# A change to a kernel

A Trainium2 kernel in raw Bass for eight cores. Each change is traced through the code before it is run; then its result is given, and at the end why.

## The inputs

From the reference program:

~~~python
D_MODEL = 1024
BATCH = 8
SEQ = 2048
DEPTH = 1
DA_HEADS = 4
DA_HEAD_DIM = 64
DA_V_DIM = 2 * DA_HEAD_DIM
RET_HEADS = 4
RET_QK_DIM = 64
RET_V_DIM = 128
RET_CHUNK = 128
Q_BLOCK = 128
D_FF = 2816
ROPE_THETA = 10000.0
EPS = 1e-6
N_MOD = 9
DA_QK_W = DA_HEADS * 2 * DA_HEAD_DIM
DA_V_W = DA_HEADS * DA_V_DIM
RET_QK_W = RET_HEADS * RET_QK_DIM
RET_V_W = RET_HEADS * RET_V_DIM
IN_SPLITS = (DA_QK_W, DA_QK_W, DA_V_W, RET_QK_W, RET_QK_W, RET_V_W, RET_V_W, D_MODEL, D_MODEL)
IN_WIDTH = 2 * DA_QK_W + DA_V_W + 2 * RET_QK_W + 2 * RET_V_W + 2 * D_MODEL
def setup_inputs(seed: int = 0) -> dict:
    key = jax.random.key(seed)
    ks = jax.random.split(key, 32)
    f32 = jnp.float32
    L = DEPTH
    D = D_MODEL
    def nrm(k, shape, scale):
        return jax.random.normal(k, shape, f32) * scale
    def gain(k, shape):
        return 1.0 + 0.05 * jax.random.normal(k, shape, f32)
    base_logit = jnp.log(2.0 ** (5.0 + jnp.arange(RET_HEADS, dtype=f32)) - 1.0)
    offset = jax.random.randint(ks[2], (BATCH, 1), 0, 1024, dtype=jnp.int32)
    positions = jnp.arange(SEQ, dtype=jnp.int32)[None, :] + offset
    return {
        'x': nrm(ks[0], (BATCH, SEQ, D), 1.0),
        'c': nrm(ks[1], (BATCH, D), 1.0),
        'positions': positions,
        'w_ada': nrm(ks[3], (L, D, N_MOD * D), D ** -0.5),
        'b_ada': nrm(ks[4], (L, N_MOD * D), 0.02),
        'norm_ffn1': gain(ks[5], (L, D)),
        'ffn1_w1': nrm(ks[6], (L, D, D_FF), D ** -0.5),
        'ffn1_w3': nrm(ks[7], (L, D, D_FF), D ** -0.5),
        'ffn1_w2': nrm(ks[8], (L, D_FF, D), D_FF ** -0.5),
        'norm_mix': gain(ks[9], (L, D)),
        'w_in': nrm(ks[10], (L, D, IN_WIDTH), D ** -0.5),
        'b_merge': nrm(ks[11], (L, 2, D), 0.02),
        'da_q_gain': gain(ks[12], (L, DA_HEAD_DIM)),
        'da_k_gain': gain(ks[13], (L, DA_HEAD_DIM)),
        'da_lambda_q1': nrm(ks[14], (L, DA_HEAD_DIM), 0.1),
        'da_lambda_k1': nrm(ks[15], (L, DA_HEAD_DIM), 0.1),
        'da_lambda_q2': nrm(ks[16], (L, DA_HEAD_DIM), 0.1),
        'da_lambda_k2': nrm(ks[17], (L, DA_HEAD_DIM), 0.1),
        'da_subln': gain(ks[18], (L, DA_V_DIM)),
        'ret_decay_f': base_logit[None] + nrm(ks[19], (L, RET_HEADS), 0.1),
        'ret_decay_b': base_logit[None] + nrm(ks[20], (L, RET_HEADS), 0.1),
        'ret_norm': gain(ks[21], (L, RET_V_DIM)),
        'w_branch_a': nrm(ks[22], (L, DA_V_W, D), DA_V_W ** -0.5),
        'w_branch_r': nrm(ks[23], (L, RET_V_W, D), RET_V_W ** -0.5),
        'w_out': nrm(ks[24], (L, D, D), D ** -0.5),
        'norm_ffn2': gain(ks[25], (L, D)),
        'ffn2_w1': nrm(ks[26], (L, D, D_FF), D ** -0.5),
        'ffn2_w3': nrm(ks[27], (L, D, D_FF), D ** -0.5),
        'ffn2_w2': nrm(ks[28], (L, D_FF, D), D_FF ** -0.5),
    }
~~~

## The kernel

This version passes the check below. Parts that the changes do not touch are left out, as marked.

~~~python
import math
import numpy as np
import concourse.bass as bass
import concourse.mybir as mybir
from concourse.bass_utils import run_bass_kernel_spmd
F32 = mybir.dt.float32
BF16 = mybir.dt.bfloat16
I32 = mybir.dt.int32
AF = mybir.ActivationFunctionType
ALU = mybir.AluOpType
AX = mybir.AxisListType
D = 1024
S = 2048
NB = 8
DFF = 2816
NCH = D // 128
NFC = DFF // 128
NT = S // 128
EPS = 1e-6
INW = 5120
LAM_INIT = 0.8 - 0.6 * math.exp(-0.3 * 0)
PI_LO = 3.1415925
TWO_PI = 2.0 * math.pi
CW1 = 6.28125
CW2 = TWO_PI - 6.28125
DSIZE = {F32: 4, BF16: 2, I32: 4}
class Sig:
    def __init__(self, nc, name, table):
        self.sem = nc.alloc_semaphore(name)
        self.n = 0
        self.now = {}
        self.known = table.get(name)
    def up(self, key=None, by=1):
        self.n += by
        self.now[key] = self.n
        return by
    def at(self, key):
        return 1 if self.known is None else self.known[key]
def write_program(nc, table):
    sigs = {}
    def sig(name):
        sigs[name] = Sig(nc, name, table)
        return sigs[name]
    def din(name, shape, dt=F32):
        return nc.dram_tensor(name, list(shape), dt, kind="ExternalInput").ap()
    x_d = din("xT", [D, S])
    out_d = nc.dram_tensor("outT", [D, S], F32, kind="ExternalOutput").ap()
# ... lines 48 to 67 left out
    arena = nc.alloc_sbuf_tensor('arena', [128, 207 * 256], F32)
    pp = [nc.alloc_psum_tensor('pp%d' % i, [128, 1024], F32) for i in range(4)]
    def view(off, dtype, shape, parts=128):
        n = math.prod(shape)
        es = DSIZE[dtype]
        assert off % 4 == 0 and off + n * es <= 207 * 1024, (off, shape)
        ap = arena.bitcast(dtype)[0:parts, off // es: off // es + n]
        if len(shape) == 2:
            ap = ap.rearrange("p (a b) -> p a b", a=shape[0])
        elif len(shape) == 3:
            ap = ap.rearrange("p (a b c) -> p a b c", a=shape[0], b=shape[1])
        elif len(shape) == 4:
            ap = ap.rearrange("p (a b c d) -> p a b c d", a=shape[0], b=shape[1], c=shape[2])
        return ap
    def ps(i, a=0, b=512):
        return pp[i // 2][:, (i % 2) * 512 + a:(i % 2) * 512 + b]
    def ps_bf4(i):
        base = (i % 2) * 1024
        return pp[i // 2].bitcast(BF16)[:, base:base + 512]
    def chunk(n):
        return slice(n * 128, (n + 1) * 128)
    K = 1024
    OFF_CONST = 64 * K
    OFF_FREE = 70 * K
    XT = view(0, F32, [NCH, S])
    at = [OFF_CONST]
    def const(dtype, shape):
        v = view(at[0], dtype, shape)
        at[0] += math.prod(shape) * DSIZE[dtype]
        return v
    ONESF = const(F32, [128]); IDB = const(BF16, [128])
    MOD = const(F32, [72]); BADA = const(F32, [72]); GAINS = const(F32, [24])
    CT = const(F32, [NCH]); SC = const(F32, [NCH])
    NA = const(F32, [24]); HG = const(F32, [24]); EPSC = const(F32, [1])
    BLKF = const(F32, [128]); RMB = const(BF16, [128]); INV = const(F32, [2]); SGN = const(F32, [1])
    GQK = const(F32, [2]); GSUB = const(F32, [1]); GRC = const(F32, [1]); DEC = const(F32, [12])
    BM = const(F32, [16]); LGN = const(F32, [12]); LG = const(F32, [12])
    ET = const(F32, [128]); DG = const(F32, [128]); XE = const(F32, [2, 128]); JV = const(F32, [2])
    GAM = const(F32, [4]); ZET = const(F32, [8])
    NLAM = const(F32, [1]); LTMP = const(F32, [8])
    assert at[0] <= OFF_FREE
    ADP = [view(OFF_FREE + 16 * K + i * 4 * K, F32, [1024]) for i in range(11)]
    ADP += [view(OFF_FREE + 84 * K + i * 4 * K, F32, [1024]) for i in range(5)]
    ACCA = [view(OFF_FREE + 122 * K + i * 4 * K, F32, [1024]) for i in range(2)]
    ADS = [view(OFF_FREE + 126 * K + i * 4 * K, F32, [1024]) for i in range(2)]
    HTG = view(OFF_FREE, BF16, [NCH, 1024])
    GT = view(OFF_FREE + 16 * K, BF16, [NFC, 1024])
# ... lines 115 to 117 left out
    O_SCR = OFF_FREE + 106 * K
    SL = [view(O_SCR + i * 2 * K, F32, [512]) for i in range(2)]
    FSQ = [view(O_SCR + 4 * K + i * 2 * K, F32, [512]) for i in range(2)]
    FRS = [view(O_SCR + 8 * K + i * 2 * K, F32, [512]) for i in range(2)]
    FTM = [view(O_SCR + 12 * K + i * 2 * K, F32, [512]) for i in range(2)]
    O_RT = OFF_FREE + 32 * K
    O_RQ = OFF_FREE + 48 * K
    O_OA = O_RQ + 25088
    O_Y = O_OA + 16 * K
    O_W = O_Y + 16 * K
    O_SC = O_W + 12 * K
    HT = view(OFF_FREE, BF16, [NCH, S])
    OAT = view(O_OA, BF16, [4, S])
    YT = view(O_Y, BF16, [4, S])
    WS = [view(O_W + i * 4 * K, BF16, [NCH, 256]) for i in range(3)]
    LQK = view(O_RQ, F32, [256]); PRD = view(O_RQ + K, F32, [128])
    POSI = view(O_RQ, I32, [S]); POSF = view(O_RQ + 8 * K, F32, [S])
    KI = view(O_RQ + 16 * K, I32, [S]); WM = view(O_RQ + 16 * K, F32, [S])
    COS = view(O_RT, F32, [S]); SIN = view(O_RT + 8 * K, F32, [S])
# ... lines 137 to 140 left out
    QT = view(O_Y, BF16, [2, S])
# ... lines 142 to 146 left out
    KT = view(O_RQ + 8 * K, BF16, [2, S])
    VA = view(O_RQ + 16 * K, BF16, [NT, 2, 130])
    PT = view(O_RQ, BF16, [3, 2, 512])
    ACS = view(O_SC, F32, [8, 129])
    T1e = view(O_SC + 5 * K, F32, [4, 128]); Oe = view(O_SC + 7 * K, F32, [4, 128]); ONe = view(O_SC + 9 * K, BF16, [4, 128])
    RC = view(O_SC + 10 * K, F32, [4, 2]); RL = view(O_SC + 10 * K + 32, F32, [4]); RSE = view(O_SC + 10 * K + 64, F32, [4])
    RQT = view(O_Y, BF16, [2, S]); RKT = view(O_Y + 8 * K, BF16, [2, S])
    VR = view(O_RQ, BF16, [NT, 512]); SG = view(O_SC, BF16, [NT, 512]); RB = view(O_RT, BF16, [NT, 4, 128])
    MK = view(O_RQ + 16 * K, F32, [2, 2, 128]); XI = view(O_RQ + 18 * K, F32, [2, 2, 128])
    ST = [view(O_RQ + (20 + 2 * i) * K, F32, [4, 128]) for i in range(2)]
    JR = view(O_RQ + 20 * K, F32, [4, 128]); YG = view(O_RQ + 22 * K, BF16, [2, 4, 128])
    SSR = view(O_RQ + 24 * K, F32, [2, 4]); RSR = view(O_RQ + 24 * K + 64, F32, [2, 4])
    O_PQ = O_SC + 16 * K
    KZ = view(O_PQ, BF16, [2, 8, 64]); PR = view(O_PQ, BF16, [2, 2, 256])
    QX = [view(O_W + (6 + 2 * i) * K, BF16, [2, 2, 2, 128]) for i in range(2)]
    MG = view(O_RT, BF16, [NCH, S])
    MWA = [view(O_W + i * 6 * K, BF16, [NCH, 128]) for i in range(2)]
    MWR = [view(O_W + i * 6 * K + 2 * K, BF16, [NCH, 128]) for i in range(2)]
    MBA = [view(O_W + i * 6 * K + 4 * K, BF16, [4, 128]) for i in range(2)]
    MBR = [view(O_W + i * 6 * K + 5 * K, BF16, [4, 128]) for i in range(2)]
    SA = [view(O_SC + i * 2 * K, F32, [512]) for i in range(2)]
    SR = [view(O_SC + 4 * K + i * 2 * K, F32, [512]) for i in range(2)]
    M1 = [view(O_SC + 8 * K + i * 2 * K, F32, [512]) for i in range(2)]
    M2 = [view(O_SC + 12 * K + i * 2 * K, F32, [512]) for i in range(2)]
    WO = [view(O_W + i * 4 * K, BF16, [NCH, 256]) for i in range(2)]
    class Scr:
        def __init__(self, off, ntok):
            self.SQ = view(off, F32, [ntok])
            self.RS = view(off + 4 * ntok, F32, [ntok])
            self.TM = [view(off + 8 * ntok + i * 4 * ntok, F32, [ntok]) for i in range(2)]
    m_scr = Scr(O_SC, 512)
    CON, CONB, CON2 = sig('const_loaded'), sig('constb_loaded'), sig('const2_loaded')
    WAL = [[sig('wada_loaded%d_%d' % (g, k)) for k in range(NCH)] for g in range(2)]
    WSTL = [sig('wada_staged%d' % i) for i in range(2)]
    XL = [[sig('x_loaded%d_%d' % (h, c)) for c in range(NCH)] for h in range(2)]
    W13L = [sig('w13_loaded%d' % i) for i in range(3)]
    W2L = [sig('w2_loaded%d' % i) for i in range(2)]
    LQL, POL = sig('lqk_loaded'), sig('pos_loaded')
    WSL = [sig('win_loaded%d' % i) for i in range(3)]
    MWL = [sig('mw_loaded%d' % i) for i in range(2)]
    WOL = [sig('wout_loaded%d' % i) for i in range(2)]
    OST = sig('out_stored')
    SIC, ADA, EPC, MODS = sig('silu_c'), sig('ada_mm'), sig('eps_set'), sig('mod_step')
    ADV = sig('ada_scaled')
    FAD = sig('ffn_norm_add')
    NSQ, NSS = sig('norm_square'), sig('norm_sum')
    NAD = sig('norm_add_mix')
    NLN, NRS, NMU, HTD = sig('norm_ln'), sig('norm_rs'), sig('norm_mult'), sig('norm_ht')
    UPA, UPB, SIL, GLU, DWN, RES = (sig('up_a'), sig('up_b'), sig('silu'), sig('glu'), sig('down'), sig('residual'))
    LAMD, LAMA, ROD, ROA = sig('lam_dve'), sig('lam_act'), sig('rope_dve'), sig('rope_act')
    ZMM, ZSQ, ZSS, ZLN, ZRS, ZQN, ZCP = (sig('z_mm'), sig('z_square'), sig('z_sum'), sig('z_ln'), sig('z_rs'),
# ... lines 198 to 200 left out
    MSD = sig('qz_va_set')
    VMM, VCA, VCD, GCA = sig('v_mm'), sig('v_copied_act'), sig('v_copied_dve'), sig('gate_silu')
    SMM, EXP, PVM = sig('score_mm'), sig('exp'), sig('pv_mm')
    ACD, EPD, EPA = sig('acc_copied'), sig('epi_dve'), sig('epi_act')
    OTP, OCD = sig('o_transposed'), sig('o_copied')
    RSD, RSA = sig('ret_setup_dve'), sig('ret_setup_act')
    RTK, RKZ, RKV, RSC, RRB = (sig('ret_kt'), sig('ret_kz'), sig('ret_kv'), sig('ret_state'), sig('ret_state_bf'))
    RSM, RMK, RQX, RPV = sig('ret_score'), sig('ret_masked'), sig('ret_qx'), sig('ret_pv')
    RQZ = sig('ret_qx_zero')
    RSQ, RRD, RLN, RRS = sig('ret_square'), sig('ret_reduce'), sig('ret_ln'), sig('ret_rs')
    RYG, RTR, RYT = sig('ret_gated'), sig('ret_transposed'), sig('ret_done')
    MGA, MGB, MGC, MGD = sig('mg_a'), sig('mg_b'), sig('mg_ga'), sig('mg_gr')
    MSA, MSR, MM1, MM2, MMG = sig('mg_sa'), sig('mg_sr'), sig('mg_m1'), sig('mg_m2'), sig('merged')
    WOM = sig('wout_mm')
    def block_of(w_d, i, shape):
        return w_d[i * 128:(i + 1) * 128, :].rearrange("p (c n) -> p c n", c=shape)
    def win_block(c0, w):
        return win_d[c0 * D:(c0 + w) * D].rearrange("(p c n) -> p c n", p=128, c=NCH)
    x_v = x_d.rearrange("(c p) s -> p c s", p=128)
    o_v = out_d.rearrange("(c p) s -> p c s", p=128)
    w1_d, w3_d, w2_d = (f1w1_d, f2w1_d), (f1w3_d, f2w3_d), (f1w2_d, f2w2_d)
    def tok(g):
        return slice(g * 512, (g + 1) * 512)
    def sp_prologue(sp):
# ... lines 225 to 237 left out
    def sp_ada(sp):
        for i in range(2 * NCH, 9 * NCH):
            g, k = i // NCH, i % NCH
            if i >= 2 * NCH + 2:
                sp.wait_ge(ADV.sem, ADV.at(((i - 2) // NCH, (i - 2) % NCH)))
            elif i == 2 * NCH:
                sp.wait_ge(ADA.sem, ADA.at(1))
            sp.dma_start(out=ADS[i % 2], in_=wada_d[i * 128:(i + 1) * 128, :]).then_inc(
                WSTL[i % 2].sem, WSTL[i % 2].up((g, k), 16))
    def act_x_loads(act):
        for c in range(NCH):
            act.dma_start(out=XT[:, c, 0:1024], in_=x_v[:, c, 0:1024]).then_inc(XL[0][c].sem, XL[0][c].up('in', 16))
    def pool_prologue(pool):
        pool.dma_start(out=IDB, in_=ident_d).then_inc(CONB.sem, CONB.up('all', 16))
        pool.dma_start(out=RMB, in_=rmat_d).then_inc(CONB.sem, CONB.up('all', 16))
    def act_prologue(act):
        act.wait_ge(CON.sem, CON.at('all'))
        act.activation(out=SC, in_=CT, func=AF.Silu).then_inc(SIC.sem, SIC.up('silu'))
# ... lines 256 to 275 left out
    def ada_ps(g):
        return ps(5, 0, 8) if g == 1 else ps(7, 0, 8)
    def pe_ada(pe, g):
        pe.wait_ge(ADV.sem, ADV.at((g, NCH - 1)))
        acc = ACCA[g] if g < 2 else ACCA[0]
        for j in range(8):
            mm = pe.matmul(ada_ps(g)[:, j:j + 1], lhsT=acc[:, j * 128:(j + 1) * 128], rhs=ONESF[:, 0:1],
                           start=True, stop=True)
        mm.then_inc(ADA.sem, ADA.up(g))
# ... lines 285 to 301 left out
    ADA_PLACES = ([(0, 'u', i) for i in range(1, 2 * NFC, 2)] + [(0, 'd', i) for i in range(2 * NCH) if i % 5 != 4]
                  + [(1, 'u', i) for i in range(0, 2 * NFC - 2, 2)])
    assert len(ADA_PLACES) == 7 * NCH
    ADA_TERM = {place: (2 + i // NCH, i % NCH) for i, place in enumerate(ADA_PLACES)}
    ADA_SUM = {(tg, kind, i + 2): g for (tg, kind, i), (g, k) in ADA_TERM.items() if k == NCH - 1}
    def dve_ada(dve, place):
        if place in ADA_SUM:
            dve_mod(dve, ADA_SUM[place])
        if place in ADA_TERM:
            dve_ada_term(dve, *ADA_TERM[place])
# ... lines 312 to 326 left out
    def act_norm_scale(act, u, n, dst):
        for c in range(NCH):
            act.wait_ge(NMU.sem, NMU.at((u, c)))
            act.activation(out=dst(c), in_=u_tm(u, c), func=AF.Identity, scale=NA[:, n * 8 + c:n * 8 + c + 1],
                           bias=MOD[:, 3 * n * 8 + c:3 * n * 8 + c + 1]).then_inc(HTD.sem, HTD.up((u, c)))
    def u_tm(u, c):
        return m_scr.TM[c % 2]
    def add_squares(eng, u, scr):
        for c in range(1, NCH):
            eng.wait_ge(NSQ.sem, NSQ.at((u, c)))
            if c >= 2:
                eng.wait_ge(NAD.sem, NAD.at((u, c - 1)))
            eng.tensor_tensor(out=scr.SQ, in0=scr.SQ, in1=scr.TM[c % 2], op=ALU.add).then_inc(
                NAD.sem, NAD.up((u, c)))
    def pe_norm(pe, u, ng, scr):
        pe.wait_ge(NAD.sem, NAD.at((u, NCH - 1)))
        for i in range(ng):
            pe.matmul(ps(6 + i % 2), lhsT=ONESF, rhs=scr.SQ[:, i * 512:(i + 1) * 512], start=True,
                      stop=True).then_inc(NSS.sem, NSS.up((u, i)))
    def dve_norm_mult(dve, u, g0, ng, scr):
        dve.wait_ge(NRS.sem, NRS.at((u, ng - 1)))
        for c in range(NCH):
            if c >= 2:
                dve.wait_ge(HTD.sem, HTD.at((u, c - 2)))
            dve.tensor_tensor(out=scr.TM[c % 2], in0=XT[:, c, g0 * 512:(g0 + ng) * 512], in1=scr.RS,
                              op=ALU.mult).then_inc(NMU.sem, NMU.up((u, c)))
    def x_ready(eng, n, g, c):
        if n == 0:
            eng.wait_ge(XL[g // 2][c].sem, XL[g // 2][c].at('in'))
        else:
            eng.wait_ge(RES.sem, RES.at((1, c, g)))
    def act_square(act, n, g, c):
        x_ready(act, n, g, c)
        if c:
            if c >= 3:
                act.wait_ge(FAD.sem, FAD.at((n, g, c - 2)))
            elif g % 2:
                act.wait_ge(FAD.sem, FAD.at((n, g - 1, NCH - 1)))
        dst = FSQ[g % 2] if c == 0 else FTM[c % 2]
        act.activation(out=dst, in_=XT[:, c, tok(g)], func=AF.Square).then_inc(NSQ.sem, NSQ.up(((n, g), c)))
    def dve_square_add(dve, n, g, c):
        dve.wait_ge(NSQ.sem, NSQ.at(((n, g), c)))
        if c >= 2:
            dve.wait_ge(FAD.sem, FAD.at((n, g, c - 1)))
        dve.tensor_tensor(out=FSQ[g % 2], in0=FSQ[g % 2], in1=FTM[c % 2], op=ALU.add).then_inc(
            FAD.sem, FAD.up((n, g, c)))
    def pe_square_sum(pe, n, g):
        pe.wait_ge(FAD.sem, FAD.at((n, g, NCH - 1)))
        if g % 2:
            pe.wait_ge(NLN.sem, NLN.at(((n, g - 1), 0)))
        pe.matmul(ps(6), lhsT=ONESF, rhs=FSQ[g % 2], start=True, stop=True).then_inc(NSS.sem, NSS.up(((n, g), 0)))
    def act_rs(act, n, g):
        act.wait_ge(NSS.sem, NSS.at(((n, g), 0)))
        if g >= 2:
            act.wait_ge(NMU.sem, NMU.at(((n, g - 2), NCH - 1)))
        act.activation(out=FRS[g % 2], in_=ps(6), func=AF.Ln, scale=1.0 / D, bias=EPSC).then_inc(
            NLN.sem, NLN.up(((n, g), 0)))
        act.wait_ge(NLN.sem, NLN.at(((n, g), 0)))
        act.activation(out=FRS[g % 2], in_=FRS[g % 2], func=AF.Exp, scale=-0.5).then_inc(
            NRS.sem, NRS.up(((n, g), 0)))
    def dve_normed(dve, n, g, c):
        i = (g % 2) * NCH + c
        if c == 0:
            dve.wait_ge(NRS.sem, NRS.at(((n, g), 0)))
            dve.wait_ge(FAD.sem, FAD.at((n, g | 1, NCH - 1)))
        if i >= 2:
            pg, pc = (g, c - 2) if c >= 2 else (g - 1, NCH - 2 + c)
            dve.wait_ge(HTD.sem, HTD.at(((n, pg), pc)))
        dve.tensor_tensor(out=FTM[c % 2], in0=XT[:, c, tok(g)], in1=FRS[g % 2], op=ALU.mult).then_inc(
            NMU.sem, NMU.up(((n, g), c)))
    def act_modulate(act, n, g, c):
        act.wait_ge(NMU.sem, NMU.at(((n, g), c)))
        act.activation(out=HTG[:, c, (g % 2) * 512:(g % 2 + 1) * 512], in_=FTM[c % 2], func=AF.Identity,
                       scale=NA[:, n * 8 + c:n * 8 + c + 1],
                       bias=MOD[:, 3 * n * 8 + c:3 * n * 8 + c + 1]).then_inc(HTD.sem, HTD.up(((n, g), c)))
    def pool_ffn(pool, n):
        i = n // 2
        for tg in range(2):
            for j in range(11):
                sl = j % 3
                if j >= 3:
                    pool.wait_ge(UPB.sem, UPB.at((n, tg, (j - 3) * 2 + 1, 1)))
                elif tg:
                    pool.wait_ge(UPB.sem, UPB.at((n, 0, (9 + sl if sl < 2 else 8) * 2 + 1, 1)))
                elif n:
                    pool.wait_ge(RES.sem, RES.at((1, NCH - 1, 3)))
                elif j == 1:
                    pool.wait_ge(WAL[1][4].sem, WAL[1][4].at('in'))
                for dst, src in ((W1s[sl], w1_d[i]), (W3s[sl], w3_d[i])):
                    pool.dma_start(out=dst, in_=block_of(src, j, NCH)).then_inc(
                        W13L[sl].sem, W13L[sl].up((n, tg, j), 16))
            for j in range(4):
                sl = j % 2
                if j >= 2:
                    pool.wait_ge(DWN.sem, DWN.at((n, tg, (j - 2) * 2 + 1, 1)))
                elif tg:
                    pool.wait_ge(DWN.sem, DWN.at((n, 0, (j + 2) * 2 + 1, 1)))
                elif n == 0:
                    pool.wait_ge(ADV.sem, ADV.at((1, NCH - 1)))
                for a, b in ((0, 6), (6, 11), (11, 17), (17, 22)):
                    pool.dma_start(out=W2s[sl][:, a:b, :], in_=block_of(w2_d[i], j, NFC)[:, a:b, :]).then_inc(
                        W2L[sl].sem, W2L[sl].up((n, tg, j), 16))
    def pe_ffn(pe, n):
# ... lines 430 to 436 left out
        for tg in range(2):
            for m in range(2 * NFC):
# ... lines 439 to 444 left out
                if m >= 2:
                    pe.wait_ge(GLU.sem, GLU.at((n, tg, f - 1, half)))
                elif tg:
                    pe.wait_ge(GLU.sem, GLU.at((n, 0, NFC - 1, half)))
                for k in range(NCH):
# ... lines 450 to 479 left out
    def act_ffn(act, n):
# ... lines 481 to 493 left out
        for tg in range(2):
            for m in range(2 * NFC):
                f, half, q = m // 2, m % 2, m % 2
                act.wait_ge(UPA.sem, UPA.at((n, tg, f, half)))
                if m >= 2:
                    act.wait_ge(GLU.sem, GLU.at((n, tg, f - 1, half)))
                elif tg:
                    act.wait_ge(GLU.sem, GLU.at((n, 0, NFC - 1, half)))
                act.activation(out=SL[q], in_=ps(2 * q), func=AF.Silu).then_inc(SIL.sem, SIL.up((n, tg, f, half)))
# ... lines 503 to 510 left out
    def dve_ffn(dve, n):
# ... lines 512 to 523 left out
        for tg in range(2):
# ... lines 525 to 537 left out
            for d in range(NCH):
                for half in range(2):
                    g = tg * 2 + half
                    dve.wait_ge(DWN.sem, DWN.at((n, tg, d, half)))
                    dve.scalar_tensor_tensor(out=XT[:, d, tok(g)], in0=ps(4 + half),
                                             scalar=HG[:, n * 8 + d:n * 8 + d + 1], in1=XT[:, d, tok(g)],
                                             op0=ALU.mult, op1=ALU.add).then_inc(RES.sem, RES.up((n, d, g)))
                    if n == 0:
# ... lines 546 to 551 left out
    def act_mixer_norm(act):
        for g in range(4):
            def x_ready(eng, c, g=g):
                eng.wait_ge(RES.sem, RES.at((0, c, g)))
# ... lines 556 to 561 left out
            if g == 0:
                act.wait_ge(DWN.sem, DWN.at((0, 1, NCH - 1, 1)))
                act.wait_ge(MODS.sem, MODS.at(('na', 1)))
            act_norm_scale(act, (1, g), 1, lambda c, g=g: HT[:, c, tok(g)])
    def pool_mixer_norm(pool):
        for g in range(4):
            add_squares(pool, (1, g), m_scr)
    def pe_mixer_norm(pe):
        for g in range(4):
            if g == 0:
                pe.wait_ge(NLN.sem, NLN.at(((0, 3), 0)))
            pe_norm(pe, (1, g), 1, m_scr)
    def dve_mixer_norm(dve):
        for g in range(4):
            dve_norm_mult(dve, (1, g), g, 1, m_scr)
    def sp_lam(sp):
        sp.wait_ge(DWN.sem, DWN.at((0, 1, NCH - 1, 1)))
        sp.dma_start(out=LQK, in_=lqk_d).then_inc(LQL.sem, LQL.up('all', 16))
# ... lines 580 to 600 left out
    def act_lam(act):
        act.wait_ge(CON2.sem, CON2.at('all'))
        act.wait_ge(LAMD.sem, LAMD.at('sum'))
        act.activation(out=LTMP[:, 2:4], in_=LTMP[:, 0:2], func=AF.Exp).then_inc(LAMA.sem, LAMA.up('exp'))
        act.activation(out=LGN, in_=DEC, func=AF.Exp, scale=-1.0).then_inc(LAMA.sem, LAMA.up('elgn'))
        act.wait_ge(LAMA.sem, LAMA.at('elgn'))
        act.activation(out=LGN, in_=LGN, func=AF.Ln, bias=1.0).then_inc(LAMA.sem, LAMA.up('lgn'))
    def sp_tables(sp, br):
        if br == 0:
            sp.wait_ge(LAMD.sem, LAMD.at('sum'))
        else:
            sp.wait_ge(PVM.sem, PVM.at((1, 1, 3, NT - 1)))
        sp.dma_start(out=POSI, in_=pos_d).then_inc(POL.sem, POL.up(br, 16))
    def dve_tables(dve, br):
        def step(ins, key):
            ins.then_inc(ROD.sem, ROD.up((br, key)))
            dve.wait_ge(ROD.sem, ROD.at((br, key)))
# ... lines 618 to 634 left out
    def act_tables(act, br):
        act.wait_ge(ROD.sem, ROD.at((br, 'sx')))
        act.activation(out=SIN, in_=SIN, func=AF.Sin, scale=SGN[:, 0:1]).then_inc(ROA.sem, ROA.up((br, 'sin')))
        act.wait_ge(ROD.sem, ROD.at((br, 'cx')))
        act.activation(out=COS, in_=COS, func=AF.Sin).then_inc(ROA.sem, ROA.up((br, 'cos')))
    LOADS = [('q', 0), ('k', 0), ('v', 0), ('q', 1), ('k', 1), ('v', 1),
             ('rq', 0), ('rk', 0), ('rq', 1), ('rk', 1), ('rv', 0), ('rv', 1), ('rg', 0), ('rg', 1)]
    COL = {'q': (0, 256), 'k': (512, 256), 'v': (1024, 256), 'rq': (1536, 128), 'rk': (1792, 128),
           'rv': (2048, 256), 'rg': (2560, 256)}
    SLOT = {load: i % 3 for i, load in enumerate(LOADS)}
    CHUNKS = {load: (2 if load[0] in 'qk' else 1) for load in LOADS if load[0][-1] in 'qk'}
    def last_mm(load):
        if load in CHUNKS:
            return ZMM, (load, CHUNKS[load] - 1, 3)
        return VMM, (load, NT - 1)
    def pool_win(pool, load):
        i = LOADS.index(load)
        sl = SLOT[load]
        c0, w = COL[load[0]]
        c0 += load[1] * w
        if i >= 3:
            mm, key = last_mm(LOADS[i - 3])
            pool.wait_ge(mm.sem, mm.at(key))
        elif i == 0:
            pool.wait_ge(DWN.sem, DWN.at((0, 1, NCH - 1, 1)))
        pool.dma_start(out=WS[sl][:, :, 0:w], in_=win_block(c0, w)).then_inc(WSL[sl].sem, WSL[sl].up(load, 16))
    def pair_units(pr):
        return [(load, hl, g) for load in (('q', pr), ('k', pr)) for hl in range(2) for g in range(4)]
    ZBANK = (0, 1, 6)
    def pe_qk_product(pe, us, pr, i):
        load, hl, g = us[i]
        sl = SLOT[load]
# ... lines 667 to 670 left out
        if i >= 3:
            pe.wait_ge(ZQN.sem, ZQN.at(us[i - 3]))
        elif pr:
            pe.wait_ge(OCD.sem, OCD.at((0, 1, 3)))
        for k in range(NCH):
            mm = pe.matmul(ps(ZBANK[i % 3]), lhsT=WS[sl][:, k, hl * 128:(hl + 1) * 128], rhs=HT[:, k, tok(g)],
                           start=(k == 0), stop=(k == NCH - 1))
        mm.then_inc(ZMM.sem, ZMM.up(us[i]))
# ... lines 679 to 712 left out
    def dve_qk(dve, pr):
# ... lines 714 to 716 left out
        for i in range(len(us) + 1):
# ... lines 718 to 722 left out
            if i >= 1:
                u, b = us[i - 1], (i - 1) % 2
                load, hl, g = u
                dve.wait_ge(ZRO.sem, ZRO.at(u))
                dve.tensor_tensor(out=ZDb[b], in0=ps(4 + b), in1=SIN[:, tok(g)], op=ALU.mult).then_inc(
                    ZT2.sem, ZT2.up(u))
                dve.wait_ge(ZT1P.sem, ZT1P.at(u))
                dve.wait_ge(ZT2.sem, ZT2.at(u))
                dst = QT if load[0] == 'q' else KT
                dve.tensor_tensor(out=dst[:, hl, tok(g)], in0=ZCb[b], in1=ZDb[b], op=ALU.add).then_inc(
                    ZQK.sem, ZQK.up(u))
    def pool_qk(pool, pr, load):
        for i, u in enumerate(pair_units(pr)):
            if u[0][0] == load:
                if pr == 0 and i == 0:
                    pool.wait_ge(ROA.sem, ROA.at((0, 'cos')))
                pool.wait_ge(ZQN.sem, ZQN.at(u))
                pool.tensor_tensor(out=ZCb[i % 2], in0=ZNb[:, i % 2, :], in1=COS[:, tok(u[2])], op=ALU.mult).then_inc(
                    ZT1P.sem, ZT1P.up(u))
    RET_UNITS = [((z, pr), 0, g) for pr in range(2) for z in ('rq', 'rk') for g in range(4)]
    def pe_rqk(pe):
        us = RET_UNITS
        for i in range(len(us) + 1):
            if i < len(us):
# ... lines 747 to 752 left out
                for k in range(NCH):
                    mm = pe.matmul(ps(i % 3), lhsT=WS[sl][:, k, 0:128], rhs=HT[:, k, tok(g)], start=(k == 0),
                                   stop=(k == NCH - 1))
                mm.then_inc(ZMM.sem, ZMM.up(us[i]))
# ... lines 757 to 762 left out
    def act_rqk(act):
        us = RET_UNITS
        for i, u in enumerate(us):
            act.wait_ge(ZMM.sem, ZMM.at(u))
            if i >= 2:
                act.wait_ge(ZQK.sem, ZQK.at(us[i - 2]))
            act.copy(out=ZNb[:, i % 2, :], in_=ps(i % 3)).then_inc(ZCP.sem, ZCP.up(u))
    def pool_rqk(pool):
        pool.wait_ge(ROA.sem, ROA.at((1, 'cos')))
        for i, u in enumerate(RET_UNITS):
            pool.wait_ge(ZCP.sem, ZCP.at(u))
            pool.tensor_tensor(out=ZCb[i % 2], in0=ZNb[:, i % 2, :], in1=COS[:, tok(u[2])], op=ALU.mult).then_inc(
                ZT1P.sem, ZT1P.up(u))
            if u[2] == 3:
                pool_win(pool, LOADS[LOADS.index(u[0]) + 3])
    def dve_rqk(dve):
        dve.wait_ge(ROA.sem, ROA.at((1, 'cos')))
        for i, u in enumerate(RET_UNITS):
            load, _, g = u
            dve.wait_ge(ZRO.sem, ZRO.at(u))
            dve.tensor_tensor(out=ZDb[i % 2], in0=ps(3 + i % 2), in1=SIN[:, tok(g)], op=ALU.mult).then_inc(
                ZT2.sem, ZT2.up(u))
            dve.wait_ge(ZT1P.sem, ZT1P.at(u))
            dve.wait_ge(ZT2.sem, ZT2.at(u))
            dst = RQT if load[0] == 'rq' else RKT
            dve.tensor_tensor(out=dst[:, load[1], tok(g)], in0=ZCb[i % 2], in1=ZDb[i % 2], op=ALU.add).then_inc(
                ZQK.sem, ZQK.up(u))
    def pe_tokens(pe, load):
        sl = SLOT[load]
        pe.wait_ge(WSL[sl].sem, WSL[sl].at(load))
        for tt in range(NT):
            b = tt % 2
            if tt >= 2:
                cp = GCA if load[0] == 'rg' else (VCA if b == 0 else VCD)
                pe.wait_ge(cp.sem, cp.at((load, tt - 2)))
            elif load == ('rg', 1):
                pe.wait_ge(GCA.sem, GCA.at((('rg', 0), NT - 2 + b)))
            elif load == ('rg', 0) or load == ('rv', 1):
                cp = VCA if b == 0 else VCD
                pe.wait_ge(cp.sem, cp.at((('rv', 1 if load[0] == 'rg' else 0), NT - 2 + b)))
            elif load != ('v', 0):
                pe.wait_ge(OCD.sem, OCD.at((0 if load == ('v', 1) else 1, 1, 3)))
            for k in range(NCH):
                mm = pe.matmul(ps(6 + b, 0, 256), lhsT=HT[:, k, tt * 128:(tt + 1) * 128], rhs=WS[sl][:, k, 0:256],
                               start=(k == 0), stop=(k == NCH - 1))
            mm.then_inc(VMM.sem, VMM.up((load, tt)))
    def act_tokens(act, load):
        if load[0] == 'rg':
            act.wait_ge(ZQK.sem, ZQK.at(RET_UNITS[-1]))
            for tt in range(NT):
                act.wait_ge(VMM.sem, VMM.at((load, tt)))
                act.activation(out=SG[:, tt, load[1] * 256:(load[1] + 1) * 256], in_=ps(6 + tt % 2, 0, 256),
                               func=AF.Silu).then_inc(
                    GCA.sem, GCA.up((load, tt)))
            return
        for tt in range(0, NT, 2):
            act.wait_ge(VMM.sem, VMM.at((load, tt)))
            act.copy(out=v_dst(load, tt), in_=v_src(load, 0)).then_inc(VCA.sem, VCA.up((load, tt)))
    def dve_tokens(dve, load):
        for tt in range(1, NT, 2):
            dve.wait_ge(VMM.sem, VMM.at((load, tt)))
            dve.tensor_copy(out=v_dst(load, tt), in_=v_src(load, 1)).then_inc(VCD.sem, VCD.up((load, tt)))
    def v_dst(load, tt):
        return VA[:, tt, :, 0:128] if load[0] == 'v' else VR[:, tt, load[1] * 256:(load[1] + 1) * 256]
    def v_src(load, b):
        src = ps(6 + b, 0, 256)
        return src.rearrange("p (h d) -> p h d", h=2) if load[0] == 'v' else src
    DA_STEPS = [(hl, qg, kt) for hl in range(2) for qg in range(4) for kt in range(NT)]
    DA_RS, DA_OUT = 9, 11
    def pe_da_scores(pe, pr, i):
        hl, qg, kt = DA_STEPS[i]
        if i >= 2:
            pe.wait_ge(EXP.sem, EXP.at((pr,) + DA_STEPS[i - 2]))
        elif i == 0:
            pe.wait_ge(ZQK.sem, ZQK.at((('k', pr), 1, 3)))
        for m in range(2):
            rows = slice(m * 64, (m + 1) * 64)
            mm = pe.matmul(ps(2 * (i % 2) + m), lhsT=KT[rows, hl, chunk(kt)], rhs=QT[rows, hl, tok(qg)],
                           start=True, stop=True)
        mm.then_inc(SMM.sem, SMM.up((pr, hl, qg, kt)))
# ... lines 843 to 857 left out
    def pe_da_out(pe, pr, hl, qg):
        pe.wait_ge(EPD.sem, EPD.at((pr, hl, qg, 'out')))
        for qt in range(4):
            tr = pe.transpose(ps_bf4(7)[:, chunk(qt)], ONe[:, qt, :], IDB)
        tr.then_inc(OTP.sem, OTP.up((pr, hl, qg)))
    def pe_da(pe, pr):
        n = len(DA_STEPS)
        pe_da_scores(pe, pr, 0)
        pe_da_scores(pe, pr, 1)
        for i in range(n):
            if i + 2 < n:
                pe_da_scores(pe, pr, i + 2)
            pe_da_pv(pe, pr, i)
            if i >= NT and i % NT == DA_OUT:
                pe_da_out(pe, pr, *DA_STEPS[i - NT][:2])
        pe_da_out(pe, pr, 1, 3)
    def act_da_rs(act, pr, hl, qg):
        u = (pr, hl, qg)
        act.wait_ge(EPD.sem, EPD.at(u + ('ss',)))
        act.activation(out=RSE, in_=RSE, func=AF.Ln, scale=1.0 / 128, bias=EPSC).then_inc(EPA.sem, EPA.up(u + ('ln',)))
        act.wait_ge(EPA.sem, EPA.at(u + ('ln',)))
        act.activation(out=RSE, in_=RSE, func=AF.Exp, scale=-0.5).then_inc(EPA.sem, EPA.up(u + ('rs',)))
    def act_da(act, pr):
        for i, (hl, qg, kt) in enumerate(DA_STEPS):
            if i >= NT and kt == DA_RS:
                act_da_rs(act, pr, *DA_STEPS[i - NT][:2])
            act.wait_ge(SMM.sem, SMM.at((pr, hl, qg, kt)))
            if i >= 3:
                act.wait_ge(PVM.sem, PVM.at((pr,) + DA_STEPS[i - 3]))
            act.activation(out=PT[:, i % 3, :, :], in_=pp[i % 2].rearrange("p (m c) -> p m c", m=2), func=AF.Exp,
                           scale=0.125).then_inc(EXP.sem, EXP.up((pr, hl, qg, kt)))
        act_da_rs(act, pr, 1, 3)
    def dve_da(dve, pr):
        for hl in range(2):
            for qg in range(4):
                u = (pr, hl, qg)
                def step(ins, key):
                    ins.then_inc(EPD.sem, EPD.up(u + (key,)))
                    dve.wait_ge(EPD.sem, EPD.at(u + (key,)))
# ... lines 897 to 916 left out
                dve.wait_ge(OTP.sem, OTP.at(u))
                dve.tensor_scalar(out=OAT[:, pr * 2 + hl, tok(qg)], in0=ps_bf4(7), scalar1=GSUB[:, 0:1], scalar2=None,
                                  op0=ALU.mult).then_inc(OCD.sem, OCD.up(u))
    def dve_da_ones(dve, pr):
        dve.memset(VA[:, :, :, 128:130], 1.0).then_inc(MSD.sem, MSD.up(('va', pr)))
# ... lines 922 to 937 left out
    def act_ret_setup(act):
        act.wait_ge(RSD.sem, RSD.at('fb'))
        act.activation(out=MK4, in_=MK4, func=AF.Exp).then_inc(RSA.sem, RSA.up('mask'))
        for pr in range(2):
            for di in range(2):
                act.activation(out=XI[:, pr, di, :], in_=XE[:, di, :], func=AF.Exp,
                               scale=LG[:, 8 + di * 2 + pr:9 + di * 2 + pr]).then_inc(RSA.sem, RSA.up('xi'))
        act.activation(out=GAM, in_=LG[:, 8:12], func=AF.Exp, scale=128.0).then_inc(RSA.sem, RSA.up('gam'))
        act.wait_ge(RSD.sem, RSD.at('zet'))
        act.activation(out=ZET, in_=ZET, func=AF.Exp).then_inc(RSA.sem, RSA.up('zet'))
    NSL = NT - 1
    def pe_rt_kt(pe, sl):
        if sl == 0:
            pe.wait_ge(ZQK.sem, ZQK.at(RET_UNITS[-1]))
        if sl >= 2:
            pe.wait_ge(RKZ.sem, RKZ.at(sl - 2))
        for i, n in enumerate((sl, NT - 1 - sl)):
            for pr in range(2):
                c = (i * 2 + pr) * 128
                tr = pe.transpose(ps_bf4(sl % 2)[:, c:c + 128], RKT[:, pr, chunk(n)], IDB)
        tr.then_inc(RTK.sem, RTK.up(sl))
# ... lines 959 to 973 left out
    def dve_rt_kz(dve, sl):
        dve.wait_ge(RTK.sem, RTK.at(sl))
        if sl == 0:
            dve.wait_ge(RSA.sem, RSA.at('zet'))
        if sl >= 2:
            dve.wait_ge(RKV.sem, RKV.at(sl - 2))
        dve.tensor_tensor(out=KZ[:, sl % 2, :, :], in0=ps_bf4(sl % 2).rearrange("p (a b) -> p a b", a=8),
                          in1=ZET.unsqueeze(2).to_broadcast([128, 8, 64]), op=ALU.mult).then_inc(RKZ.sem, RKZ.up(sl))
# ... lines 982 to 994 left out
    def act_rt_state(act, sl):
        act.wait_ge(RSC.sem, RSC.at(sl))
        st = ST[(sl + 1) % 2]
        act.activation(out=RB[:, sl + 1, 0:2, :], in_=st[:, 0:2, :], func=AF.Copy, scale=0.125).then_inc(
            RRB.sem, RRB.up((sl, 'f')))
        act.activation(out=RB[:, NSL - 1 - sl, 2:4, :], in_=st[:, 2:4, :], func=AF.Copy, scale=0.125).then_inc(
            RRB.sem, RRB.up(sl))
    def pe_rt_scores(pe, n):
        if n >= 2:
            pe.wait_ge(RMK.sem, RMK.at(n - 2))
        elif n == 1:
            pe.wait_ge(RSC.sem, RSC.at(NSL - 1))
        for h in range(4):
            pr, rows = h // 2, slice((h % 2) * 64, (h % 2 + 1) * 64)
            mm = pe.matmul(ps(2 * (n % 2) + h % 2, pr * 128, (pr + 1) * 128), lhsT=RKT[rows, pr, chunk(n)],
                           rhs=RQT[rows, pr, chunk(n)], start=True, stop=True)
        mm.then_inc(RSM.sem, RSM.up(n))
    def rt_y(n):
        return 4 + n % 3
# ... lines 1014 to 1032 left out
    def pe_rt_out(pe, n):
        pe.wait_ge(RYG.sem, RYG.at(n))
        if n == 0:
            pe.wait_ge(GCA.sem, GCA.at((('rg', 1), NT - 1)))
        if n >= 1:
            pe.wait_ge(RYT.sem, RYT.at(n - 1))
        for h in range(4):
            tr = pe.transpose(ps_bf4(7)[:, h * 128:(h + 1) * 128], YG[:, n % 2, h, :], IDB)
        tr.then_inc(RTR.sem, RTR.up(n))
    def pe_rt(pe):
        pe_rt_kt(pe, 0)
        for sl in range(NSL):
# ... lines 1045 to 1063 left out
            if n >= 2:
                pool.wait_ge(RPV.sem, RPV.at(n - 2))
            for hh in range(2):
                rows = slice(hh * 64, (hh + 1) * 64)
                qx = pool.tensor_tensor(out=QX[n % 2][rows, hh, :, :, :],
                                        in0=RQT[rows, :, chunk(n)].unsqueeze(2).to_broadcast([64, 2, 2, 128]),
                                        in1=XI[rows, :, :, :], op=ALU.mult)
            qx.then_inc(RQX.sem, RQX.up(n))
    def act_rt(act):
        for sl in range(NSL):
            act_rt_state(act, sl)
        for i in range(1, NT + 4):
            if i <= NT:
                n = i - 1
                act.wait_ge(RPV.sem, RPV.at(n))
                if n >= 1:
                    act.wait_ge(RRD.sem, RRD.at(n - 1))
                act.activation(out=JR, in_=ps(rt_y(n)).rearrange("p (a b) -> p a b", a=4), func=AF.Square).then_inc(
                    RSQ.sem, RSQ.up(n))
            if 2 <= i <= NT + 1:
                n = i - 2
                act.wait_ge(RRD.sem, RRD.at(n))
                act.activation(out=RSR[:, n % 2, :], in_=SSR[:, n % 2, :], func=AF.Ln, scale=1.0 / 128,
                               bias=EPSC).then_inc(RLN.sem, RLN.up(n))
                act.wait_ge(RLN.sem, RLN.at(n))
                act.activation(out=RSR[:, n % 2, :], in_=RSR[:, n % 2, :], func=AF.Exp, scale=-0.5).then_inc(
                    RRS.sem, RRS.up(n))
            if i >= 4:
                n = i - 4
                act.wait_ge(RTR.sem, RTR.at(n))
                act.activation(out=YT[:, :, chunk(n)], in_=ps_bf4(7).rearrange("p (a b) -> p a b", a=4),
                               func=AF.Copy, scale=GRC[:, 0:1]).then_inc(RYT.sem, RYT.up(n))
    def dve_rt(dve):
        dve_rt_kz(dve, 0)
        for sl in range(NSL):
            if sl + 1 < NSL:
                dve_rt_kz(dve, sl + 1)
            dve_rt_scan(dve, sl)
        for i in range(NT + 3):
            if i < NT:
                dve.wait_ge(RSM.sem, RSM.at(i))
                if i == 0:
                    dve.wait_ge(RSD.sem, RSD.at('mask'))
                if i >= 2:
                    dve.wait_ge(RPV.sem, RPV.at(i - 2))
                dve.tensor_tensor(out=PR[:, i % 2, :, :], in0=pp[i % 2].rearrange("p (a b) -> p a b", a=2)[:, :, 0:256],
                                  in1=MK.rearrange("p a b c -> p a (b c)"), op=ALU.mult).then_inc(RMK.sem, RMK.up(i))
            if 2 <= i <= NT + 1:
                n = i - 2
                dve.wait_ge(RSQ.sem, RSQ.at(n))
                dve.tensor_reduce(out=SSR[:, n % 2, :], in_=JR, axis=AX.X, op=ALU.add).then_inc(RRD.sem, RRD.up(n))
            if i >= 3:
                n = i - 3
                dve.wait_ge(RRS.sem, RRS.at(n))
                if n >= 2:
                    dve.wait_ge(RTR.sem, RTR.at(n - 2))
                for h in range(4):
                    yg = dve.scalar_tensor_tensor(out=YG[:, n % 2, h, :], in0=ps(rt_y(n), h * 128, (h + 1) * 128),
                                                  scalar=RSR[:, n % 2, h:h + 1], in1=SG[:, n, h * 128:(h + 1) * 128],
                                                  op0=ALU.mult, op1=ALU.mult)
                yg.then_inc(RYG.sem, RYG.up(n))
    def pool_merge(pool, d):
        sl = d % 2
        if d >= 2:
            pool.wait_ge(MGD.sem, MGD.at((d - 2, 3)))
        elif d == 1:
            pool.wait_ge(RPV.sem, RPV.at(NT - 1))
        for dst, src in ((MWA[sl], win_block(3072 + d * 128, 128)), (MWR[sl], win_block(4096 + d * 128, 128)),
                         (MBA[sl], block_of(wba_d, d, 4)), (MBR[sl], block_of(wbr_d, d, 4))):
            pool.dma_start(out=dst, in_=src).then_inc(MWL[sl].sem, MWL[sl].up(d, 16))
    def pool_wout(pool):
        for j in range(4):
            sl = j % 2
            if j < 2:
                pool.wait_ge(MGD.sem, MGD.at((6 + j, 3) if j == 0 else (NCH - 1, 3)))
            else:
                pool.wait_ge(WOM.sem, WOM.at(((j - 2) * 2 + 1, 3)))
            pool.dma_start(out=WO[sl], in_=block_of(wout_d, j, NCH)).then_inc(WOL[sl].sem, WOL[sl].up(j, 16))
    def merge_before(d, tq):
        i = d * 4 + tq - 2
        return (i // 4, i % 4) if i >= 0 else None
    def pe_merge(pe):
        for d in range(NCH):
            sl = d % 2
            pe.wait_ge(MWL[sl].sem, MWL[sl].at(d))
            for tq in range(4):
                b = tq % 2
                was = merge_before(d, tq)
                if was:
                    pe.wait_ge(MM1.sem, MM1.at(was))
                    pe.wait_ge(MM2.sem, MM2.at(was))
                elif b == 1:
                    pass
                if d == 0 and tq == 0:
                    pe.wait_ge(OCD.sem, OCD.at((1, 1, 3)))
                    pe.wait_ge(RYT.sem, RYT.at(NT - 1))
                for c in range(4):
                    mm = pe.matmul(ps(b * 4), lhsT=MBA[sl][:, c, :], rhs=OAT[:, c, tok(tq)], start=(c == 0),
                                   stop=(c == 3))
                mm.then_inc(MGA.sem, MGA.up((d, tq)))
                for c in range(4):
                    mm = pe.matmul(ps(b * 4 + 1), lhsT=MBR[sl][:, c, :], rhs=YT[:, c, tok(tq)], start=(c == 0),
                                   stop=(c == 3))
                mm.then_inc(MGB.sem, MGB.up((d, tq)))
                for k in range(NCH):
                    mm = pe.matmul(ps(b * 4 + 2), lhsT=MWA[sl][:, k, :], rhs=HT[:, k, tok(tq)], start=(k == 0),
                                   stop=(k == NCH - 1))
                mm.then_inc(MGC.sem, MGC.up((d, tq)))
                for k in range(NCH):
                    mm = pe.matmul(ps(b * 4 + 3), lhsT=MWR[sl][:, k, :], rhs=HT[:, k, tok(tq)], start=(k == 0),
                                   stop=(k == NCH - 1))
                mm.then_inc(MGD.sem, MGD.up((d, tq)))
        pe.wait_ge(MMG.sem, MMG.at((NCH - 1, 1)))
        for d in range(NCH):
            j, dl = d // 2, d % 2
            if dl == 0:
                pe.wait_ge(WOL[j % 2].sem, WOL[j % 2].at(j))
            for tq in range(4):
                if d == 0 and tq < 2:
                    pe.wait_ge(MMG.sem, MMG.at((NCH - 1, 2 + tq)))
                else:
                    i = d * 4 + tq - 2
                    pe.wait_ge(RES.sem, RES.at((1, i // 4, i % 4)))
                for k in range(NCH):
                    mm = pe.matmul(ps(tq % 2), lhsT=WO[j % 2][:, k, dl * 128:(dl + 1) * 128], rhs=MG[:, k, tok(tq)],
                                   start=(k == 0), stop=(k == NCH - 1))
                mm.then_inc(WOM.sem, WOM.up((d, tq)))
    def act_merge(act):
        for d in range(NCH):
            for tq in range(4):
                b = tq % 2
                was = merge_before(d, tq)
                act.wait_ge(MGC.sem, MGC.at((d, tq)))
                if was:
                    act.wait_ge(MM2.sem, MM2.at(was))
                act.activation(out=SA[b], in_=ps(b * 4 + 2), func=AF.Sigmoid, bias=BM[:, d:d + 1]).then_inc(
                    MSA.sem, MSA.up((d, tq)))
                act.wait_ge(MGD.sem, MGD.at((d, tq)))
                act.activation(out=SR[b], in_=ps(b * 4 + 3), func=AF.Sigmoid, bias=BM[:, 8 + d:9 + d]).then_inc(
                    MSR.sem, MSR.up((d, tq)))
    def dve_merge(dve):
        for d in range(NCH):
            for tq in range(4):
                b = tq % 2
                was = merge_before(d, tq)
                dve.wait_ge(MGA.sem, MGA.at((d, tq)))
                dve.wait_ge(MSA.sem, MSA.at((d, tq)))
                dve.tensor_tensor(out=M1[b], in0=ps(b * 4), in1=SA[b], op=ALU.mult).then_inc(
                    MM1.sem, MM1.up((d, tq)))
                dve.wait_ge(MGB.sem, MGB.at((d, tq)))
                dve.wait_ge(MSR.sem, MSR.at((d, tq)))
                dve.tensor_tensor(out=M2[b], in0=ps(b * 4 + 1), in1=SR[b], op=ALU.mult).then_inc(
                    MM2.sem, MM2.up((d, tq)))
                dve.wait_ge(MM2.sem, MM2.at((d, tq)))
                dve.tensor_tensor(out=MG[:, d, tok(tq)], in0=M1[b], in1=M2[b], op=ALU.add).then_inc(
                    MMG.sem, MMG.up((d, tq)))
        dve.wait_ge(MODS.sem, MODS.at(('hg', 1)))
        for d in range(NCH):
            for tq in range(4):
                dve.wait_ge(WOM.sem, WOM.at((d, tq)))
                dve.scalar_tensor_tensor(out=XT[:, d, tok(tq)], in0=ps(tq % 2), scalar=HG[:, 8 + d:9 + d],
                                         in1=XT[:, d, tok(tq)], op0=ALU.mult, op1=ALU.add).then_inc(
                    RES.sem, RES.up((1, d, tq)))
    def sp_out(sp):
        for tg in range(2):
            for d in range(NCH):
                sp.wait_ge(RES.sem, RES.at((2, d, tg * 2 + 1)))
                sp.dma_start(out=o_v[:, d, tg * 1024:(tg + 1) * 1024],
                             in_=XT[:, d, tg * 1024:(tg + 1) * 1024]).then_inc(OST.sem, OST.up((tg, d), 16))
        sp.wait_ge(OST.sem, OST.at((1, NCH - 1)))
    with nc.Block() as block:
        @block.tensor
        def _(pe):
            pe_ffn(pe, 0)
            pe_mixer_norm(pe)
            for pr in range(2):
# ... lines 1240 to 1313 left out
        def _(sp):
            sp_prologue(sp)
            sp_ada(sp)
            sp_lam(sp)
            sp_tables(sp, 0)
            sp_tables(sp, 1)
            sp_out(sp)
    return {name: s.now for name, s in sigs.items()}
def build_program():
    table = write_program(bass.Bass("TRN2", target_bir_lowering=False), {})
    nc = bass.Bass("TRN2", target_bir_lowering=False)
    write_program(nc, table)
    return nc
_CACHE = {}
def _consts():
    return {
# ... lines 1330 to 1337 left out
        "xe": np.tile(np.concatenate([np.arange(1, 129), np.arange(128, 0, -1)])[None, :], (128, 1)).astype(np.float32),
        "jv": np.stack([127 - np.arange(128), np.arange(128)], axis=1).astype(np.float32),
    }
def _rmat():
    r = np.zeros((128, 128), dtype=np.float32)
    for m in range(128):
        src = (m // 64) * 64 + ((m % 64) + 32) % 64
        r[src, m] = 1.0
    return r
def _inv():
    j = (np.arange(128) % 32).astype(np.float32)
    inv0 = (1.0 / (np.float32(10000.0) ** (np.arange(0, 64, 2, dtype=np.float32) / np.float32(64)))).astype(np.float32)
    inv1 = (1.0 / (np.float32(10000.0) ** np.linspace(0.0, 1.0, 32, dtype=np.float32))).astype(np.float32)
    idx = np.arange(128) % 32
    return np.stack([inv0[idx], inv1[idx]], axis=1).astype(np.float32)
def _etab():
    c = np.arange(128, dtype=np.float32)
    return (c[None, :] - c[:, None]).astype(np.float32)
def kernel(**inp):
# ... lines 1357 to 1360 left out
    A = lambda a: np.ascontiguousarray(a)
# ... lines 1362 to 1364 left out
    def blocks(w, cols):
        k, n = w.shape
        return A(w.reshape(k // 128, 128, n // cols, cols).transpose(2, 1, 0, 3))
# ... lines 1368 to 1387 left out
    shared["gqk"] = A(np.stack([np.tile(inp['da_q_gain'][0], 2), np.tile(inp['da_k_gain'][0], 2)], axis=1).astype(f32))
# ... lines 1389 to 1409 left out
~~~

## The check

Each version is built for the chip and then run in the instruction-level simulator with its race detector on. The run must end, and the outputs must be finite and agree with the reference within bounds. A version can fail by a data race, a semaphore race, a deadlock, NaN or inf, wrong values, a read of memory that it has not written, or a refusal by the build. The simulator fills memory that was never written with NaN and refuses most reads of bytes that still belong to an earlier tile.

## Change 1, to the kernel above

~~~diff
--- before.py
+++ after.py
@@ -1125,7 +1125,7 @@
     def pool_merge(pool, d):
         sl = d % 2
         if d >= 2:
-            pool.wait_ge(MGD.sem, MGD.at((d - 2, 3)))
+            pool.wait_ge(MGB.sem, MGB.at((d - 2, 3)))
         elif d == 1:
             pool.wait_ge(RPV.sem, RPV.at(NT - 1))
         for dst, src in ((MWA[sl], win_block(3072 + d * 128, 128)), (MWR[sl], win_block(4096 + d * 128, 128)),
@@ -1135,7 +1135,7 @@
         for j in range(4):
             sl = j % 2
             if j < 2:
-                pool.wait_ge(MGD.sem, MGD.at((6 + j, 3) if j == 0 else (NCH - 1, 3)))
+                pool.wait_ge(MGB.sem, MGB.at((6 + j, 3) if j == 0 else (NCH - 1, 3)))
             else:
                 pool.wait_ge(WOM.sem, WOM.at(((j - 2) * 2 + 1, 3)))
             pool.dma_start(out=WO[sl], in_=block_of(wout_d, j, NCH)).then_inc(WOL[sl].sem, WOL[sl].up(j, 16))
@@ -1152,8 +1152,14 @@
                 if was:
                     pe.wait_ge(MM1.sem, MM1.at(was))
                     pe.wait_ge(MM2.sem, MM2.at(was))
-                elif b == 1:
-                    pass
+                for k in range(NCH):
+                    mm = pe.matmul(ps(b * 4 + 2), lhsT=MWA[sl][:, k, :], rhs=HT[:, k, tok(tq)], start=(k == 0),
+                                   stop=(k == NCH - 1))
+                mm.then_inc(MGC.sem, MGC.up((d, tq)))
+                for k in range(NCH):
+                    mm = pe.matmul(ps(b * 4 + 3), lhsT=MWR[sl][:, k, :], rhs=HT[:, k, tok(tq)], start=(k == 0),
+                                   stop=(k == NCH - 1))
+                mm.then_inc(MGD.sem, MGD.up((d, tq)))
                 if d == 0 and tq == 0:
                     pe.wait_ge(OCD.sem, OCD.at((1, 1, 3)))
                     pe.wait_ge(RYT.sem, RYT.at(NT - 1))
@@ -1165,14 +1171,6 @@
                     mm = pe.matmul(ps(b * 4 + 1), lhsT=MBR[sl][:, c, :], rhs=YT[:, c, tok(tq)], start=(c == 0),
                                    stop=(c == 3))
                 mm.then_inc(MGB.sem, MGB.up((d, tq)))
-                for k in range(NCH):
-                    mm = pe.matmul(ps(b * 4 + 2), lhsT=MWA[sl][:, k, :], rhs=HT[:, k, tok(tq)], start=(k == 0),
-                                   stop=(k == NCH - 1))
-                mm.then_inc(MGC.sem, MGC.up((d, tq)))
-                for k in range(NCH):
-                    mm = pe.matmul(ps(b * 4 + 3), lhsT=MWR[sl][:, k, :], rhs=HT[:, k, tok(tq)], start=(k == 0),
-                                   stop=(k == NCH - 1))
-                mm.then_inc(MGD.sem, MGD.up((d, tq)))
         pe.wait_ge(MMG.sem, MMG.at((NCH - 1, 1)))
         for d in range(NCH):
             j, dl = d // 2, d % 2
~~~

### Trace

1. The diff in order.
 - `pool_merge`: for d >= 2 the reload of weight slot d % 2 waits on MGB(d-2,3), formerly MGD(d-2,3).
 - `pool_wout`: for j < 2 the loads wait on MGB(6,3) and MGB(7,3).
 - `pe_merge`: an empty `elif` goes. The two gate groups (MWA into `ps(b*4+2)`, MWR into `ps(b*4+3)`) move ahead of the OCD/RYT waits and of the MBA/MBR groups. The old copy is removed.

2. Is MGB still the last use of a slot? PE order per (d,tq) is now MGC, MGD, MGA, MGB, and MGB sits on the last matmul of the YT group. The Trainium skill's TensorE page states that matmuls start and complete in program order. For d=2, MGB(0,3) therefore follows every read of MWA[0], MWR[0], MBA[0] and MBR[0]. For d=7, MGB(5,3) does the same for slot 1.

3. `pool_wout` byte ranges: WO[0] is O_W+0..4K, WO[1] is O_W+4K..8K. Slot 0 spans 0..6K and slot 1 spans 6K..12K. WO[0] overwrites MWA[0] and MWR[0], last read at d=6, covered by MGB(6,3). WO[1] overwrites MBA[0]/MBR[0] (d=6) and MWA[1] (d=7), covered by MGB(7,3), value 32 of 32. MGB only rises, from PE alone, so neither threshold can be met by another increment.

4. First trip, d=0 tq=0, b=0: gates now write banks 2 and 3 before `pe.wait_ge(RYT.sem, RYT.at(NT - 1))`. Who last used those banks? `pe_rt_scores` at n=15 writes `ps(2 * (n % 2) + h % 2)`, banks 2 and 3, and `dve_rt` reads `pp[1]` for RMK(15) at i=15. Could that read be pending? `pe_rt_out(15)` waits RYG(15), which DVE raises at i=18, after RMK(15) on its strict FIFO. RTR(15) must be issued by that function, since ACT's RYT(15) waits for it. The bodies of `pe_rt` and the PE block are partly left out, but printed `pe_merge` can only meet its RYT wait if RTR(15) is issued earlier on PE. The banks are free.

5. Operands of the early gates: MWA[0] and MWR[0] follow `pe.wait_ge(MWL[sl].sem, MWL[sl].at(d))`, which stays at the head of d. HT was already read by PE for the token projections. OAT and YT are read only by the groups left after the OCD and RYT waits.

6. The moved MGC(0,0) also releases ACT sooner. SA[0] is O_SC..+2K, over SG rows 0 and 1; SR[0] at +4K is over rows 4 and 5. Does DVE still read SG? Its last read is the RYG(15) instruction, and PE passed RYG(15) before issuing the gates. MGC thus carries that order to ACT. ACT's own RYT(15), the end of `act_rt`, also waited for RTR(15), itself behind RYG(15).

7. Trip d=0 tq=1, b=1: banks 6 and 7 come first, with no `was`. Bank 7 held transposes read by ACT until RYT(15); PE waited for that within tq=0, earlier in its queue. Banks 4 to 6 held `rt_y`, whose last reads precede RYG(15). No gap here.

8. Middle trip d=3 tq=2: was=(3,0), same b=0. Gates rewrite banks 2 and 3, which ACT read for SA and SR. PE waits MM2(3,0); DVE issued that after MSA(3,0) and MSR(3,0), so both ACT reads are finished. Banks 0 and 1 are covered by MM1 and MM2. Last trip d=7 tq=3 has was=(7,1), likewise.

9. Cycle check: at tq=0 PE holds for RYT(15), raised by ACT before its merge loop; that needs RTR(15), already issued. ACT needs MGC then MGD, DVE needs MGA, MSA, MGB, MSR; the new PE order serves all without depending on a later item. The pool's wait for MGB(d-2,3) needs only weights already loaded.

10. After the loop, output matmuls on banks 0 and 1 keep waits on MMG(7,1), (7,2), (7,3). MMG(7,2) follows the DVE reads of banks 0 and 1. Group flags, shapes and bank per group are unaltered, so the arithmetic is identical.

11. Weighing: no fault was found. The riskiest new access is the early write of banks 2 and 3 at (0,0), closed by `pe.wait_ge(RYG.sem, RYG.at(n))` with n=15. The forecast is that the version passes.

Verdict before the run: it passes the check (chance of passing: 95 in 100).

### Result

The version passed the check. It also gave the right result on a Trainium2 chip.

## Why change 1 passed

A near version failed with a data race:

~~~text
RaceCondition: Single-core race (core 0)
WRITE(arena) without proper synchronization with prior op READ(arena) which is PE instruction #6629, but this WRITE is only synchronized with PE instructions through #6628. The current op is SDMA packets on SWDGE queue 0 (qPoolDynamic) engines 0,1,2,3,4,5,6,7,8,9,10,11,12,13,14,15 (#102 on engine 0).
Prior Instruction I-7874 :  PE Matmult out=[dt.float32@pp2_set:[[1024, 128], [1, 512]]] in=[dt.bfloat16@arena_set+74496:[[105984, 128], [1, 512]], dt.bfloat16@arena_set+91392:[[105984, 128], [1, 128]]] start_tensor_calc=True stop_tensor_calc=False tile_size=(128, 128) tile_position=(0, 0) 
[cut]
~~~

From that version to this one:

~~~diff
--- before.py
+++ after.py
@@ -1126,5 +1126,5 @@
         sl = d % 2
         if d >= 2:
-            pool.wait_ge(MGD.sem, MGD.at((d - 2, 3)))
+            pool.wait_ge(MGB.sem, MGB.at((d - 2, 3)))
         elif d == 1:
             pool.wait_ge(RPV.sem, RPV.at(NT - 1))
@@ -1136,5 +1136,5 @@
             sl = j % 2
             if j < 2:
-                pool.wait_ge(MGD.sem, MGD.at((6 + j, 3) if j == 0 else (NCH - 1, 3)))
+                pool.wait_ge(MGB.sem, MGB.at((6 + j, 3) if j == 0 else (NCH - 1, 3)))
             else:
                 pool.wait_ge(WOM.sem, WOM.at(((j - 2) * 2 + 1, 3)))
~~~

The order inside each trip is now MGC, MGD, MGA, MGB, so MGB marks the last reader of a weight slot. The place that could break is the slot reload, and `pool.wait_ge(MGB.sem, MGB.at((d - 2, 3)))` keeps it right: the Trainium skill (TensorE) states that matmuls start and complete in program order, so that count covers all four weight tiles.

The near version has the new matmul order but waits for MGD there. Its message names a matmul into the start of pp2, which is bank 4, so b=1. Its moving operand, element 74496, is OAT column 1536 (tq=3, c=0). Its weights, element 91392, are byte 182784 = O_W+4K, which is MBA[0]. The reload was synchronized only through #6628, the last MGD matmul, while #6629 still reads MBA[0]. The d is not printed; d=2 reloading after d=0 is likely. The rule comes from the code and the message: a DMA overwriting a weight slot must wait for a count that covers its last reader.

Recounting O_W, the `pool_wout` wait alone would be harmless with MGD: WO[0] covers MWA[0]/MWR[0], read for the last time no later than MGD(6,3), the count it waits for, and WO[1] covers MBA[0]/MBR[0] of d=6 and MWA[1], all read before MGD(7,3), the count it waits for.

The trace in hindsight. The forecast was right. Step 2 decided it: the wait follows the last reader, and the near run shows the race without that.

Step 9 is false in "needs only weights already loaded": MGB(d-2,3) also stands behind the OCD and RYT waits and, from the third trip on, the MM1/MM2 waits. The conclusion holds, since none of those depends on the reload.

Step 4 and step 6 rest partly on left-out lines (`pe_rt` and the PE block); that RTR(15) is issued before `pe_merge` was inferred from its RYT wait, and the pass agrees with it. The recounted banks, byte ranges, MGB total of 32 and `was` pairs in the other steps hold.

To carry over. When matmul groups that share a weight slot are reordered on the PE, find which group now reads the slot last and check that every reload of the slot waits for a count that covers that group.
